# A change to a kernel

A Trainium2 kernel in Tile. Each change is traced through the code before it is run; then its result is given, and at the end why.

## The inputs

From the reference program:

~~~python
D_MODEL = 1024
BATCH = 1
SEQ = 1024
DEPTH = 1
N_META = 16
D_MIX = D_MODEL
D_ATTN = D_MIX // 2
D_CONV = D_MIX - D_ATTN
ATTN_HEADS = 4
HEAD_DIM = D_ATTN // (2 * ATTN_HEADS)
V_HEAD_DIM = 2 * HEAD_DIM
ROPE_DIM = HEAD_DIM // 4
ROPE_THETA = 500000.0
CONV_WIDTH = 31
D_FF = 4 * D_MODEL
Q_BLOCK = 128
EPS = 1e-6
N_Q_COLS = ATTN_HEADS * 2 * HEAD_DIM
N_K_COLS = ATTN_HEADS * 2 * HEAD_DIM
N_V_COLS = ATTN_HEADS * V_HEAD_DIM
N_C_COLS = 2 * D_CONV
D_IN = N_Q_COLS + N_K_COLS + N_V_COLS + N_C_COLS
kernel_name = "hymba_diffattn_conformer_hybrid"
_drawn_inputs = setup_inputs
def setup_inputs(seed: int = 0) -> dict:
    key = jax.random.key(seed)
    ks = jax.random.split(key, 20)
    f = jnp.float32
    n = lambda k, shape, s: (jax.random.normal(k, shape, f) * s).astype(f)
    return {
        "x": n(ks[0], (BATCH, SEQ, D_MODEL), 1.0),
        "meta_tokens": n(ks[1], (N_META, D_MODEL), 1.0),
        "norm1_gain": 1.0 + n(ks[2], (DEPTH, D_MODEL), 0.02),
        "w_in": n(ks[3], (DEPTH, D_MODEL, D_IN), D_MODEL ** -0.5),
        "q_norm_gain": 1.0 + n(ks[4], (DEPTH, HEAD_DIM), 0.02),
        "k_norm_gain": 1.0 + n(ks[5], (DEPTH, HEAD_DIM), 0.02),
        "lambda_q1": n(ks[6], (DEPTH, HEAD_DIM), 0.1),
        "lambda_k1": n(ks[7], (DEPTH, HEAD_DIM), 0.1),
        "lambda_q2": n(ks[8], (DEPTH, HEAD_DIM), 0.1),
        "lambda_k2": n(ks[9], (DEPTH, HEAD_DIM), 0.1),
        "subln_gain": 1.0 + n(ks[10], (DEPTH, V_HEAD_DIM), 0.02),
        "conv_w": n(ks[11], (DEPTH, CONV_WIDTH, D_CONV), CONV_WIDTH ** -0.5),
        "conv_b": n(ks[12], (DEPTH, D_CONV), 0.02),
        "conv_ln_gain": 1.0 + n(ks[13], (DEPTH, D_CONV), 0.02),
        "conv_ln_bias": n(ks[14], (DEPTH, D_CONV), 0.02),
        "w_out": n(ks[15], (DEPTH, D_MIX, D_MODEL), D_MIX ** -0.5),
        "norm2_gain": 1.0 + n(ks[16], (DEPTH, D_MODEL), 0.02),
        "w_up": n(ks[17], (DEPTH, D_MODEL, D_FF), D_MODEL ** -0.5),
        "w_down": n(ks[18], (DEPTH, D_FF, D_MODEL), D_FF ** -0.5),
    }
def setup_inputs(seed=0):
    import zlib
    import numpy as np
    out = dict(_drawn_inputs(seed))
    spreads = {}
    factors = {'norm1_gain': 2.851,
     'q_norm_gain': 6.126,
     'k_norm_gain': 5.251,
     'lambda_q1': 4.294,
     'lambda_k2': 8.0,
     'subln_gain': 5.054,
     'conv_b': 4.123,
     'conv_ln_gain': 6.486,
     'conv_ln_bias': 7.658,
     'norm2_gain': 3.51}
    for name, (base, spread) in spreads.items():
        noise = np.random.default_rng([zlib.crc32(name.encode()), seed]).standard_normal(out[name].shape)
        drawn = base * np.exp(spread * noise) if base else spread * noise
        out[name] = __import__('jax').numpy.asarray(drawn.astype(out[name].dtype))
    for name, factor in factors.items():
        out[name] = (out[name] * factor).astype(out[name].dtype)
    return out
~~~

## The kernel

This version passes the check below. Parts that the changes do not touch are left out, as marked.

~~~python
import math
from contextlib import ExitStack
import concourse.bass as bass
import concourse.tile as tile
from concourse import mybir
from concourse.masks import make_identity
from concourse._compat import with_exitstack
F32 = mybir.dt.float32
F32R = mybir.dt.float32r
BF16 = mybir.dt.bfloat16
AF = mybir.ActivationFunctionType
ALU = mybir.AluOpType
AX = mybir.AxisListType
P = 128
D = 1024
NT = 8
NMETA = 16
# ... lines 18 to 24 stand in the diff
NSLOT = 7
MASKED = -1e30
LATER = -200000
# ... lines 28 to 33 stand in the diff
    tc: tile.TileContext,
    x: bass.AP,
    meta: bass.AP,
    w_in: bass.AP,
    q_gain: bass.AP,
    k_gain: bass.AP,
    lams: bass.AP,
    cols: bass.AP,
    taps: bass.AP,
    rope: bass.AP,
    ngains: bass.AP,
    w_out: bass.AP,
    w_up: bass.AP,
    w_down: bass.AP,
    out: bass.AP,
):
    nc = tc.nc
    V, S, T, G = nc.vector, nc.scalar, nc.tensor, nc.gpsimd
    cp = ctx.enter_context(tc.tile_pool(name="cp", bufs=1))
# ... lines 53 to 61 stand in the diff
        return sp.tile(shape, dt, tag="tmp", name=name, bufs=4)
# ... lines 63 to 69 stand in the diff
    ident = cp.tile([P, P], F32, tag="ident", name="ident")
    make_identity(nc, ident)
    identb = cp.tile([P, P], BF16, tag="identb", name="identb")
    V.tensor_copy(identb, ident)
    maskb = cp.tile([P, P], BF16, tag="maskb", name="maskb")
    G.memset(maskb, 0.0)
    G.affine_select(out=maskb, in_=maskb, compare_op=ALU.is_ge, fill=MASKED, base=0,
# ... lines 77 to 100 stand in the diff
                for hf in range(2)]
    wpool = [None]
    wp_a = tc.tile_pool(name="wp_a", bufs=3, reuse_waits="tile")
    wpool[0] = wp_a.__enter__()
    cv_pool = tc.tile_pool(name="cv_pool", bufs=1, side="right", reuse_waits="tile")
    cvp = cv_pool.__enter__()
    xm = cp.tile([P, 2, 8, NMETA], F32R, tag="xm", name="xm")
    mraw = slot([NMETA, D], F32, "mraw")
    nc.sync.dma_start(mraw, meta)
    xs = [slot([P, 4, D], F32, f"xs{g}") for g in range(2)]
    for t in range(2):
        nc.sync.dma_start(xs[0][:, t, :], x[t * P:(t + 1) * P, :])
    gains = cp.tile([P, 2, 8], F32, tag="gains", name="gains")
    nc.sync.dma_start(gains, ngains)
    xT = []
    for c in range(4):
        xT.append(slot([P, 2, 8, 260], F32R, f"xT{c}"))
    def xcol(t):
        return 4 + P * (t % 2)
    def norm_tile(src, parts, dst):
        ss = small([P, 1], "ss")
# ... lines 122 to 129 stand in the diff
                k = hf * 4 + q
                T.transpose(bank[:, q, :parts], src[:, k * P:(k + 1) * P], ident[:parts, :parts])
            dst(hf, bank)
    def meta_dst(hf, bank):
        split(xm[:, 0, 4 * hf:4 * hf + 4, :], xm[:, 1, 4 * hf:4 * hf + 4, :], bank[:, :, :NMETA])
    norm_tile(mraw, NMETA, meta_dst)
# ... lines 136 to 139 left out
    def x_tile(t):
        def tok_dst(hf, bank):
            c0 = xcol(t)
            split(xT[t // 2][:, 0, 4 * hf:4 * hf + 4, c0:c0 + P],
                  xT[t // 2][:, 1, 4 * hf:4 * hf + 4, c0:c0 + P], bank)
        norm_tile(xs[t // 4][:, t % 4, :], P, tok_dst)
    x_tile(0)
    x_tile(1)
    wu = [load_in(3)]
    for t in range(2, 8):
        nc.sync.dma_start(xs[t // 4][:, t % 4, :], x[t * P:(t + 1) * P, :])
    for t in range(2, 8):
# ... lines 152 to 182 stand in the diff
    V.tensor_tensor(out=lpr, in0=lraw[:, 0:2, :], in1=lraw[:, 2:4, :], op=ALU.mult)
    lsum = cp.tile([P, 2], F32, tag="lsum", name="lsum")
    V.tensor_reduce(lsum, lpr, axis=AX.X, op=ALU.add)
    lexp = cp.tile([P, 2], F32, tag="lexp", name="lexp")
    S.activation(lexp, lsum, AF.Exp)
# ... lines 188 to 205 stand in the diff
        T.matmul(ps, st[1], mv[0], start=False, stop=last)
    for jp in range(2):
# ... lines 208 to 214 stand in the diff
            pu = []
            for ag in range(2):
                ps = pa.tile([P, 512], F32, tag="mm", name="pu")[:, :260]
                f0 = 256 * jj + P * ag
                for k in range(8):
                    wk = w[k // 4]
                    three(ps, (wk[:, 0, k % 4, f0:f0 + P], wk[:, 1, k % 4, f0:f0 + P]),
                          (xT[c][:, 0, k, :], xT[c][:, 1, k, :]), k == 0, k == 7)
# ... lines 223 to 236 stand in the diff
            else:
                c0 = xcol(t)
                st = (xT[t // 2][:, 0, k, c0:c0 + P], xT[t // 2][:, 1, k, c0:c0 + P])
            wk = w[k // 4]
            three(ps, st, (wk[:, 0, k % 4, :], wk[:, 1, k % 4, :]), k == 0, k == 7)
        return ps
    def sumsq(ps, n):
        ss = small([P, 8], "ss8")
        for g in range(8):
            junk = sp.tile([P, HD], BF16, tag="junk", name="junk3", bufs=2)
            S.activation(junk[:n], ps[:, g * HD:(g + 1) * HD], AF.Square, accum_out=ss[:n, g:g + 1])
        return ss
    def rope_inplace(v, tab, tt, n):
        m1 = tmp([P, 2, 8, 16], F32, "rot")
        for ab in range(2):
            V.tensor_tensor(out=m1[:n, ab], in0=v[:, :, 0:16],
                            in1=tab[:n, tt, ab, :].unsqueeze(1).broadcast_to([n, 8, 16]), op=ALU.mult)
        V.tensor_tensor(out=v[:, :, 0:8], in0=m1[:n, 0, :, 0:8], in1=m1[:n, 1, :, 8:16], op=ALU.add)
# ... lines 255 to 275 stand in the diff
            ktf = kt.bitcast(F32).rearrange("p h b d -> p (h b d)")
# ... lines 277 to 347 stand in the diff
        qt_lo = qt[:, 256:384].rearrange("p (c d) -> p c d", c=2)
        S.activation(qt_dup, qsrc.unsqueeze(2).broadcast_to([P, 2, 2, HD]), AF.Copy)
        V.tensor_tensor(out=qt_lo, in0=qsrc, in1=qt_dup[:, :, 0, :].bitcast(F32), op=ALU.subtract)
        qtf = qt.bitcast(F32)
# ... lines 352 to 363 stand in the diff
            kt = kst[h // 2][:, 2 * (h % 2) + c, :]
            rows = slice(64 * c, 64 * c + 64)
            lsum_ = l0s[:, i, h:h + 1] if c == 0 else l1
            def score(ps, k0, k1):
                diag = k1 == nkeys
                T.matmul(ps, uq[:, c, :], kt[:, k0:k1], start=True, stop=False)
                T.matmul(ps, uq[rows, 2, :], kt[rows, k0:k1], start=False, stop=not diag)
                if diag:
                    T.matmul(ps[:, k1 - k0 - P:k1 - k0], identb, maskb, start=False, stop=True)
            sps = pb.tile([P, 1024], F32, tag="s", name="sps")
            lead = 0
            mx = small([P, 2], "mx", 4)
# ... lines 376 to 382 stand in the diff
            if nmain <= 512:
                base = 0
                score(sps[:, 0:nmain], lead, nkeys)
            else:
                hfw = nmain // 2
                base = 512 - hfw
                score(sps[:, base:512], lead, lead + hfw)
                score(sps[:, 512:512 + hfw], lead + hfw, nkeys)
            smain = sps[:, base:base + nmain]
            V.tensor_reduce(mx[:, 0:1], smain, axis=AX.X, op=ALU.max)
            if lead:
                V.tensor_tensor(out=mx[:, 0:1], in0=mx[:, 0:1], in1=mx[:, 1:2], op=ALU.max)
            V.scalar_tensor_tensor(bias, mx[:, 0:1], -1.0, r8[:, i, g:g + 1], ALU.mult, ALU.mult)
            S.activation(pt[:, c, lead:nkeys], smain, AF.Exp, bias=bias[:, 0:1], scale=r8[:, i, g:g + 1],
                         accum_out=lsum_)
            if lead:
                le = small([P, 1], "le")
                S.activation(pt[:, c, 0:lead], msp, AF.Exp, bias=bias[:, 0:1], scale=r8[:, i, g:g + 1],
                             accum_out=le)
                V.tensor_tensor(out=lsum_, in0=lsum_, in1=le, op=ALU.add)
# ... lines 403 to 447 stand in the diff
        for h in range(NH):
            T.transpose(bank[:, h, :], osb[:, h, :], ident)
        mt = ma[i // 4]
        cs = slice((i % 4) * P, (i % 4) * P + P)
# ... lines 452 to 459 stand in the diff
        else:
            ps = pool.tile([P, 512], F32, tag="mm", name="po")
        cs = slice((t % 4) * P, (t % 4) * P + P)
        src = m[t // 4]
        for e in range(4):
            three(ps, (src[:, 0, e, cs], src[:, 1, e, cs]), (w[:, 0, e, :], w[:, 1, e, :]), e == 0, e == 3)
        return ps
# ... lines 467 to 521 stand in the diff
        cs = slice((t % 4) * P, (t % 4) * P + P)
        if t % 4 == 3:
            hn[t // 4] = [slot([P, 2, 4, 512], F32R, f"hn{t // 4}{kf}") for kf in range(2)]
        ss = small([P, 1], "ss")
# ... lines 526 to 543 stand in the diff
    def load_up(b):
        return [load_half(w_up[512 * hf:512 * hf + 512, 512 * b:512 * b + 512], f"wup{hf}",
                          gains[:, 1, 4 * hf:4 * hf + 4]) for hf in range(2)]
    def load_down(b):
        return [load_half(w_down[512 * b:512 * b + 512, 512 * nh:512 * nh + 512], f"wdn{nh}",
                          pool=aux if nh else None) for nh in range(2)]
    wup = load_up(0)
    wdn = load_down(0)
# ... lines 552 to 558 stand in the diff
                for k in range(8):
                    w = wup[k // 4]
                    mv = hn[c][k // 4]
                    three(ps, (w[:, 0, k % 4, f * P:(f + 1) * P], w[:, 1, k % 4, f * P:(f + 1) * P]),
                          (mv[:, 0, k % 4, :], mv[:, 1, k % 4, :]), k == 0, k == 7)
                r = tmp([P, 512], F32, "r")
                S.activation(r, ps, AF.Relu)
                V.tensor_tensor(out=r, in0=r, in1=r, op=ALU.mult)
                split(dst[:, 0, f, :], dst[:, 1, f, :], r)
# ... lines 568 to 570 left out
        for t in reversed(range(NT)):
            hv = h2[t // 4][:, t % 4, :]
            src = at[t // 4]
            cs = slice((t % 4) * P, (t % 4) * P + P)
            for nh in range(2):
                ps = pcm.tile([P, 512], F32, tag="mm", name="pd")
                for f in range(4):
                    three(ps, (src[:, 0, f, cs], src[:, 1, f, cs]), (wdn[nh][:, 0, f, :], wdn[nh][:, 1, f, :]),
                          f == 0, f == 3)
                hs = hv[:, 512 * nh:512 * nh + 512]
                V.tensor_tensor(out=hs, in0=hs, in1=ps, op=ALU.add)
                if b == NB - 1:
                    nc.sync.dma_start(out[t * P:(t + 1) * P, 512 * nh:512 * nh + 512], hs)
        wdn = nwdn
def kernel(**inputs):
# ... lines 586 to 589 left out
    w_in = f["w_in"][0]
# ... lines 591 to 597 left out
    wu = w_in[:, 1536:].reshape(D, 2, 4, P).transpose(0, 2, 1, 3).reshape(D, 1024)
    w_all = np.concatenate([w_in[:, :1536], wu], axis=1)
    ngains = np.stack([f["norm1_gain"][0].reshape(8, P).T, f["norm2_gain"][0].reshape(8, P).T], axis=1)
    cols = np.zeros((P, 4, 4), np.float32)
    for n, name in enumerate(("conv_b", "conv_ln_gain", "conv_ln_bias")):
        cols[:, :, n] = f[name][0].reshape(4, P).T
    cols[:, 0, 3] = f["subln_gain"][0]
    taps = f["conv_w"][0].reshape(TAPS, 4, P).transpose(2, 1, 0)
    arrs = [
        ("x", f["x"][0]),
        ("meta", f["meta_tokens"]),
        ("w_in", w_all),
# ... lines 610 to 616 left out
        ("w_out", f["w_out"][0]),
        ("w_up", f["w_up"][0]),
        ("w_down", f["w_down"][0]),
    ]
    nc = bacc.Bacc("TRN2", target_bir_lowering=False, num_devices=1, dynamic_dma_scratch_size=512)
    arrays, args = {}, []
    for name, a in arrs:
        a = np.ascontiguousarray(a)
# ... lines 625 to 631 stand in the diff
~~~

## The check

Each version is built for the chip and then run in the instruction-level simulator with its race detector on. The run must end, and the outputs must be finite and agree with the reference within bounds. A version can fail by a data race, a semaphore race, a deadlock, NaN or inf, wrong values, a read of memory that it has not written, or a refusal by the build. The simulator fills memory that was never written with NaN and refuses most reads of bytes that still belong to an earlier tile. Tile gives a tile its slot at its first write; tiles of one tag take their slots in the order in which the code first writes them, while other ready work may be reordered; a deadlock over slots is found when the kernel is built.

## Change 1, to the kernel above

~~~diff
--- before.py
+++ after.py
@@ -18,7 +18,6 @@
 NPOS = NMETA + NT * P
 NH = 4
 HD = 64
-LAG = 14
 TAPS = 31
 NF = 4096
 EPS = 1e-6
@@ -28,6 +27,21 @@
 LOOK = 2
 UQB = 3
 FIN = 2
+VPOS = 4
+SPOS = 6
+APOS = 1
+CACT = [-4] * 4 + [-1, -1, 0, 0]
+VBANK = "xsxsxxxxx"
+C0 = 2
+CS = 1.0
+W0 = 17
+AOUT = (21, 21, 22, 23, 24, 25, 26, 27, 28, 29, 31, 32)
+KLAG = 1
+KACT = False
+YD = 3
+CSP = 1
+BLAG = 1
+PRI = -150
 @with_exitstack
 def hybrid_layer_kernel(
     ctx: ExitStack,
@@ -53,9 +67,9 @@
     sp = ctx.enter_context(tc.tile_pool(name="sp", bufs=3))
     big = ctx.enter_context(tc.tile_pool(name="big", bufs=NSLOT))
     dr = ctx.enter_context(tc.tile_pool(name="dr", bufs=1, space=bass.MemoryType.DRAM))
+    trp = ctx.enter_context(tc.tile_pool(name="trp", bufs=2, space=bass.MemoryType.PSUM))
     ps_a = tc.tile_pool(name="ps_a", bufs=6, space=bass.MemoryType.PSUM, reuse_waits="tile")
     pa = ps_a.__enter__()
-    tr = [pa, "tr", 2]
     def slot(shape, dt, name):
         return big.tile(shape, dt, tag="slot", name=name)
     def tmp(shape, dt, name):
@@ -63,7 +77,8 @@
     def small(shape, name, bufs=2):
         return sp.tile(shape, F32, tag=name, name=name, bufs=bufs)
     def tr_bank(name):
-        return tr[0].tile([P, 4, P], F32, tag=tr[1], name=name, bufs=tr[2])
+        return trp.tile([P, 4, P], F32, tag="tr", name=name)
+    RS = G
     warm = cp.tile([P, 1], F32, tag="warm", name="warm")
     G.memset(warm, 0.0)
     S.activation(warm, warm, AF.Exp)
@@ -77,24 +92,27 @@
                     pattern=[[-1, P]], channel_multiplier=1)
     mhalf = cp.tile([P, 8], F32, tag="mhalf", name="mhalf")
     G.memset(mhalf, -0.5)
-    def rsqrt_of(dst, ss, scale, n, parts=P):
-        ms = small([P, 8], "ms", 4)
-        G.tensor_scalar(ms[:parts, :n], ss, scale, EPS, ALU.mult, ALU.add)
-        G.tensor_tensor(out=dst, in0=ms[:parts, :n], in1=mhalf[:parts, :n], op=ALU.pow)
+    def rsqrt_of(dst, ss, eps):
+        parts, n = ss.shape
+        ms = small([P, 8], "ms", 4)[:parts, :n]
+        RS.tensor_scalar(ms, ss, eps, None, ALU.add)
+        G.tensor_tensor(out=dst, in0=ms, in1=mhalf[:parts, :n], op=ALU.pow)
     def split(hi, lo, src):
         S.activation(hi, src, AF.Copy)
         V.tensor_tensor(out=lo, in0=src, in1=hi.bitcast(F32), op=ALU.subtract)
+    def load_row(w, src, k, gain=None):
+        raw = sp.tile([P, 512], F32, tag="raw", name="raw", bufs=4)
+        nc.sync.dma_start(raw, src[k * P:(k + 1) * P, :])
+        if gain is None:
+            split(w[:, 0, k, :], w[:, 1, k, :], raw)
+        else:
+            g = gain[:, k:k + 1]
+            S.activation(w[:, 0, k, :], raw, AF.Identity, scale=g)
+            V.scalar_tensor_tensor(w[:, 1, k, :], raw, g, w[:, 0, k, :].bitcast(F32), ALU.mult, ALU.subtract)
     def load_half(src, name, gain=None, pool=None):
         w = (pool or wpool[0]).tile([P, 2, 4, 512], F32R, tag="slot", name=name)
         for k in range(4):
-            raw = sp.tile([P, 512], F32, tag="raw", name="raw", bufs=4)
-            nc.sync.dma_start(raw, src[k * P:(k + 1) * P, :])
-            if gain is None:
-                split(w[:, 0, k, :], w[:, 1, k, :], raw)
-            else:
-                g = gain[:, k:k + 1]
-                S.activation(w[:, 0, k, :], raw, AF.Identity, scale=g)
-                V.scalar_tensor_tensor(w[:, 1, k, :], raw, g, w[:, 0, k, :].bitcast(F32), ALU.mult, ALU.subtract)
+            load_row(w, src, k, gain)
         return w
     def load_in(g):
         return [load_half(w_in[512 * hf:512 * hf + 512, 512 * g:512 * g + 512], f"w{g}{hf}", gains[:, 0, 4 * hf:4 * hf + 4])
@@ -122,8 +140,8 @@
         junk = sp.tile([P, D], BF16, tag="tmp", name="junk", bufs=4)
         S.activation(junk[:parts, :], src, AF.Square, accum_out=ss[:parts])
         rs = small([P, 1], "rs")
-        rsqrt_of(rs[:parts], ss[:parts], 1.0 / D, 1, parts)
-        V.tensor_scalar(src, src, rs[:parts, 0:1], None, ALU.mult)
+        rsqrt_of(rs[:parts], ss[:parts], D * EPS)
+        V.tensor_scalar(src, src, rs[:parts, 0:1], D ** 0.5, ALU.mult, ALU.mult)
         for hf in range(2):
             bank = tr_bank("xtr")
             for q in range(4):
@@ -152,31 +170,35 @@
         x_tile(t)
     cvec = cp.tile([P, 4, 4], F32, tag="cvec", name="cvec")
     nc.sync.dma_start(cvec, cols)
-    cw = cp.tile([P, 4, TAPS], F32, tag="cw", name="cw")
+    cw = cvp.tile([P, 4, TAPS], F32, tag="cw", name="cw")
     nc.sync.dma_start(cw, taps)
     V.tensor_scalar(cw, cw, 0.5, None, ALU.mult)
     lnh = cp.tile([P, 2, 4], F32, tag="lnh", name="lnh")
     V.tensor_scalar(lnh[:, 0, :], cvec[:, :, 1], 0.5, None, ALU.mult)
     V.tensor_scalar(lnh[:, 1, :], cvec[:, :, 2], 0.5, None, ALU.mult)
     gsub = cp.tile([P, 1], F32, tag="gsub", name="gsub")
-    V.tensor_scalar(gsub, cvec[:, 0, 3:4], 1.0 - 0.2, None, ALU.mult)
+    V.tensor_scalar(gsub, cvec[:, 0, 3:4], (1.0 - 0.2) * P ** 0.5, None, ALU.mult)
     gq = tmp([P, HD], F32, "gq")
     gk = tmp([P, HD], F32, "gk")
     nc.sync.dma_start(gq, q_gain.partition_broadcast(P))
     nc.sync.dma_start(gk, k_gain.partition_broadcast(P))
     rtab = tmp([P, 9, 2, 8], F32, "rtab")
     nc.sync.dma_start(rtab, rope)
-    qtab = cp.tile([P, 9, 2, 16], F32, tag="qtab", name="qtab")
-    ktab = cp.tile([P, 9, 2, 16], F32, tag="ktab", name="ktab")
+    tab_pool = tc.tile_pool(name="tab_pool", bufs=1, side="right", reuse_waits="tile")
+    tbp = tab_pool.__enter__()
+    qtab = tbp.tile([P, 9, 2, 16], F32, tag="qtab", name="qtab")
+    ktab = tbp.tile([P, 9, 2, 16], F32, tag="ktab", name="ktab")
     for tab, g in ((qtab, gq), (ktab, gk)):
         for half in range(2):
             gh = g[:, 8 * half:8 * half + 8].unsqueeze(1).broadcast_to([P, 9, 8])
             V.tensor_tensor(out=tab[:, :, 0, 8 * half:8 * half + 8], in0=rtab[:, :, 0, :], in1=gh, op=ALU.mult)
             V.tensor_tensor(out=tab[:, :, 1, 8 * half:8 * half + 8], in0=rtab[:, :, 1, :], in1=gh, op=ALU.mult)
         V.tensor_scalar(tab[:, :, 1, 8:16], tab[:, :, 1, 8:16], -1.0, None, ALU.mult)
+    V.tensor_scalar(qtab, qtab, HD ** 0.5, None, ALU.mult)
     gqk = cp.tile([P, HD], F32, tag="gqk", name="gqk")
     V.memset(gqk, 1.0)
     V.tensor_tensor(out=gqk[:, 16:], in0=gq[:, 16:], in1=gk[:, 16:], op=ALU.mult)
+    V.tensor_scalar(gqk[:, 16:], gqk[:, 16:], HD ** 0.5, None, ALU.mult)
     lraw = tmp([P, 4, HD], F32, "lraw")
     nc.sync.dma_start(lraw, lams.partition_broadcast(P))
     lpr = tmp([P, 2, HD], F32, "lpr")
@@ -188,18 +210,47 @@
     nlam = cp.tile([P, 1], F32, tag="nlam", name="nlam")
     V.tensor_tensor(out=nlam, in0=lexp[:, 1:2], in1=lexp[:, 0:1], op=ALU.subtract)
     V.tensor_scalar(nlam, nlam, -(0.8 - 0.6 * math.exp(-0.3 * 0)), None, ALU.add)
-    acc = []
-    def cvt(n, name):
-        return cvp.tile([P, NPOS], F32, tag="cv", name=name, bufs=6)[:, :n]
-    def conv(j, hb):
-        a = cvt(D, f"acc{j}")
-        acc.append(a)
+    NK = NPOS // 2
+    KO = NMETA // 2
+    csum = cvp.tile([P, 4, 15], F32, tag="csum", name="csum")
+    V.tensor_tensor(out=csum, in0=cw[:, :, 30:1:-2], in1=cw[:, :, 29::-2], op=ALU.add)
+    cb2 = cvp.tile([P, 4], F32, tag="cb2", name="cb2")
+    V.tensor_scalar(cb2, cvec[:, :, 0], 2.0, None, ALU.mult)
+    yt = cvp.tile([P, 4, NPOS], F32, tag="yt", name="yt")
+    def fir(dst, src, k0, tap, n, bias, ka, kb):
+        if bias is None:
+            S.activation(dst[:, ka - k0:kb - k0], src[:, ka:kb], AF.Copy, scale=tap(0))
+        else:
+            S.activation(dst[:, ka - k0:kb - k0], src[:, ka:kb], AF.Identity, bias=bias, scale=tap(0))
+        for d in range(1, n):
+            lo = max(ka, d)
+            o = dst[:, lo - k0:kb - k0]
+            V.scalar_tensor_tensor(o, src[:, lo - d:kb - d], tap(d), o, ALU.mult, ALU.add)
+    cab = {}
+    def conv_taps(j, ka, kb, which):
+        hb = yt[:, j, :].rearrange("p (s k) -> p s k", s=2)
+        def even(d):
+            return cw[:, j, TAPS - 1 - 2 * d:TAPS - 2 * d]
+        def odd(d):
+            return cw[:, j, TAPS - 2 - 2 * d:TAPS - 1 - 2 * d]
+        def both(d):
+            return csum[:, j, d:d + 1] if d < 15 else even(d)
         with tc.high_priority(offset=LATER):
-            S.activation(a, hb[:, TAPS - 1 - LAG:], AF.Identity, bias=cvec[:, j, 0:1], scale=cw[:, j, TAPS - 1:TAPS])
-            for w in range(TAPS - 2, -1, -1):
-                lo = max(0, LAG - w)
-                o = a[:, lo:]
-                V.scalar_tensor_tensor(o, hb[:, lo + w - LAG:w - LAG + D], cw[:, j, w:w + 1], o, ALU.mult, ALU.add)
+            if ka == 0:
+                cab[j] = [cvp.tile([P, NK - KO + o], F32, tag=n, name=n) for n, o in (("ca", 0), ("cb", 1), ("cc", 0))]
+            ca, cb, cc = cab[j]
+            if "a" in which:
+                fir(ca, hb[:, 0, :], KO, even, 16, cvec[:, j, 0:1], max(ka, KO), kb)
+            if "b" in which:
+                fir(cb, hb[:, 1, :], KO - 1, odd, 15, None, max(ka, KO - 1), kb)
+            if "c" in which:
+                xs_ = cvp.tile([P, NK], F32, tag="cx", name="cx")
+                V.tensor_tensor(out=xs_, in0=hb[:, 0, :], in1=hb[:, 1, :], op=ALU.add)
+                fir(cc, xs_, KO, both, 16, cb2[:, j:j + 1], KO, NK)
+                y = yt[:, j, 0:D].rearrange("p (k s) -> p k s", s=2)
+                V.tensor_tensor(out=y[:, :, 0], in0=ca, in1=cb[:, 0:NK - KO], op=ALU.add)
+                V.tensor_tensor(out=cc, in0=cc, in1=ca, op=ALU.subtract)
+                V.tensor_tensor(out=y[:, :, 1], in0=cc, in1=cb[:, 1:], op=ALU.subtract)
     def three(ps, st, mv, first, last):
         T.matmul(ps, st[0], mv[0], start=first, stop=False)
         T.matmul(ps, st[0], mv[1], start=False, stop=False)
@@ -208,7 +259,6 @@
         if jp == 1:
             wu.append(load_in(4))
         w = wu[jp]
-        hb = [cvt(NPOS, f"hb{2 * jp + jj}") for jj in range(2)]
         order = [(0, 0), (0, 1)] if jp == 0 else []
         order += [(c, jj) for jj in range(2) for c in range(4) if (c, jj) not in order]
         for c, jj in order:
@@ -223,14 +273,20 @@
                 pu.append(ps)
             th = tmp([P, 260], F32, "th")
             S.activation(th, pu[1], AF.Tanh, scale=0.5)
-            for n0, n1, c0 in ((4, 260, NMETA + 256 * c), (0, 4, 4 * c)):
-                V.scalar_tensor_tensor(hb[jj][:, c0:c0 + n1 - n0], th[:, n0:n1], 1.0, pu[0][:, n0:n1],
-                                       ALU.add, ALU.mult)
-            if c == 3:
-                conv(2 * jp + jj, hb[jj])
-    def proj(w, t):
+            for n0, n1, k0 in ((4, 260, KO + P * c), (0, 4, 2 * c)):
+                dst = yt[:, 2 * jp + jj, :].rearrange("p (s k) -> p k s", s=2)[:, k0:k0 + (n1 - n0) // 2, :]
+                V.scalar_tensor_tensor(dst, th[:, n0:n1].rearrange("p (k s) -> p k s", s=2), 1.0,
+                                       pu[0][:, n0:n1].rearrange("p (k s) -> p k s", s=2), ALU.add, ALU.mult)
+            j = 2 * jp + jj
+            if j == 0 and c == CSP:
+                conv_taps(0, 0, KO + P * (CSP + 1), "ab")
+            if j == 0 and c == 3 and CSP < 3:
+                conv_taps(0, KO + P * (CSP + 1), NK, "abc")
+            elif c == 3 and j > 0:
+                conv_taps(j, 0, NK, "abc")
+    def proj(w, t, bank=None):
         n = NMETA if t is None else P
-        ps = pa.tile([P, 512], F32, tag="mm", name="pq")[:n, :]
+        ps = (pa.tile([P, 512], F32, tag="mm", name="pq") if bank is None else bank)[:n, :]
         for k in range(8):
             if t is None:
                 st = (xm[:, 0, k, :], xm[:, 1, k, :])
@@ -255,21 +311,30 @@
         V.tensor_tensor(out=v[:, :, 8:16], in0=m1[:n, 0, :, 8:16], in1=m1[:n, 1, :, 0:8], op=ALU.add)
     wk_ = load_in(1)
     kst = [slot([P, 4, NPOS], F32R, f"kst{hp}") for hp in range(2)]
-    for tt in range(9):
-        t = None if tt == 0 else tt - 1
+    kpend = []
+    kn_pool = tc.tile_pool(name="kn_pool", bufs=2, side="right", reuse_waits="tile")
+    knp = kn_pool.__enter__()
+    def k_front(tt):
         n = NMETA if tt == 0 else P
-        c0 = 0 if tt == 0 else NMETA + P * t
-        ps = proj(wk_, t)
+        ps = proj(wk_, None if tt == 0 else tt - 1)
         ss = sumsq(ps, n)
         rk = small([P, 8], "rk")
-        rsqrt_of(rk[:n], ss[:n], 1.0 / HD, 8, n)
-        kn = cvp.tile([P, 512], F32, tag="kn", name="kn", bufs=2)[:n]
+        rsqrt_of(rk[:n], ss[:n], HD * EPS)
+        kn = knp.tile([P, 512], F32, tag="kn", name="kn", bufs=KLAG + 1)[:n]
         kv = kn.rearrange("p (g d) -> p g d", d=HD)
-        V.tensor_tensor(out=kv, in0=ps.rearrange("p (g d) -> p g d", d=HD),
-                        in1=rk[:n].unsqueeze(2).broadcast_to([n, 8, HD]), op=ALU.mult)
+        if KACT:
+            for g in range(8):
+                S.activation(kv[:, g, :], ps[:, g * HD:(g + 1) * HD], AF.Identity, scale=rk[:n, g:g + 1])
+        else:
+            V.tensor_tensor(out=kv, in0=ps.rearrange("p (g d) -> p g d", d=HD),
+                            in1=rk[:n].unsqueeze(2).broadcast_to([n, 8, HD]), op=ALU.mult)
         rope_inplace(kv, ktab, tt, n)
+        return tt, kn
+    def k_back(tt, kn):
+        n = NMETA if tt == 0 else P
+        c0 = 0 if tt == 0 else NMETA + P * (tt - 1)
         for hp in range(2):
-            kt = cvp.tile([P, 2, 4, HD], F32R, tag="kt", name="kt", bufs=2)[:n]
+            kt = knp.tile([P, 2, 4, HD], F32R, tag="kt", name="kt", bufs=2)[:n]
             src = kn.rearrange("p (a h c d) -> p a h c d", a=2, h=2, c=2)[:, hp]
             split(kt[:, :, 0::3, :], kt[:, :, 1:3, :], src)
             bank = tr_bank("ktr")
@@ -277,71 +342,72 @@
             for q in range(4):
                 T.transpose(bank[:, q, :n], ktf[:, q * P:(q + 1) * P], ident[:n, :n])
             S.activation(kst[hp][:, :, c0:c0 + n], bank[:, :, :n], AF.Copy)
+    for tt in range(9 + KLAG):
+        if tt < 9:
+            kpend.append(k_front(tt))
+        if tt >= KLAG:
+            k_back(*kpend.pop(0))
+    kn_pool.__exit__(None, None, None)
     wq_ = load_in(0)
     qs = slot([P, NT, 512], F32, "qs")
     r8 = cp.tile([P, NT, 8], F32, tag="r8", name="r8")
     for t in range(NT):
         ps = proj(wq_, t)
         ss = sumsq(ps, P)
-        rsqrt_of(r8[:, t, :], ss, 1.0 / HD, 8)
-        G.tensor_scalar(r8[:, t, :], r8[:, t, :], HD ** -0.5, None, ALU.mult)
+        rsqrt_of(r8[:, t, :], ss, HD * EPS)
         qv = qs[:, t, :].rearrange("p (g d) -> p g d", d=HD)
         V.tensor_tensor(out=qv, in0=ps.rearrange("p (g d) -> p g d", d=HD),
                         in1=gqk.unsqueeze(1).broadcast_to([P, 8, HD]), op=ALU.mult)
         V.tensor_tensor(out=qv[:, :, 0:1], in0=qv[:, :, 0:1], in1=qv[:, :, 0:1], op=ALU.max)
         rope_inplace(qv, qtab, t + 1, P)
     wv_ = load_in(2)
-    vs = []
-    for t in range(NT):
-        ps = proj(wv_, t)
-        if t % 4 == 0:
-            vs.append(slot([P, 4, NH, 2, P], F32R, f"vs{t // 4}"))
-        dst = vs[t // 4][:, t % 4]
-        split(dst[:, :, 0, :], dst[:, :, 1, :], ps.rearrange("p (h e) -> p h e", h=NH))
-    ps = proj(wv_, None)
-    wp_a.__exit__(None, None, None)
-    at_pool = tc.tile_pool(name="at_pool", bufs=2, reuse_waits="tile")
-    ap = at_pool.__enter__()
-    vm = ap.tile([NMETA, NH, 2, P], F32R, tag="vm", name="vm", bufs=1)
-    split(vm[:, :, 0, :], vm[:, :, 1, :], ps.rearrange("p (h e) -> p h e", h=NH))
+    vs, mc = [], []
     ps_a.__exit__(None, None, None)
+    tab_pool.__exit__(None, None, None)
     ps_b = tc.tile_pool(name="ps_b", bufs=2, space=bass.MemoryType.PSUM, reuse_waits="tile")
     pb = ps_b.__enter__()
-    tr[:] = [pb, "tr", 2]
-    cn = slot([P, NT, 512], F32, "cn")
-    for t in range(NT):
+    st_pool = tc.tile_pool(name="st_pool", bufs=1, side="right", reuse_waits="tile")
+    stp = st_pool.__enter__()
+    def xbank(name):
+        return pb.tile([P, 4, P], F32, tag="x", name=name, bufs=2).rearrange("p a b -> p (a b)")
+    def vbank(t):
+        if VBANK[t] == "x":
+            return xbank("pv")
+        return pb.tile([P, 1024], F32, tag="s", name="pv")[:, :512]
+    def conv_norm(t):
+        cs = slice(t * P, (t + 1) * P)
         bank = tr_bank("ctr")
         for j in range(4):
-            T.transpose(bank[:, j, :], acc[j][:, t * P:(t + 1) * P], ident)
-        ct = cn[:, t, :]
-        S.activation(ct, bank.rearrange("p a b -> p (a b)"), AF.Copy)
+            T.transpose(bank[:, j, :], yt[:, j, cs], ident)
+        flat = bank.rearrange("p a b -> p (a b)")
         st6 = small([P, 6], "st6")
-        V.bn_stats(st6, ct)
+        V.bn_stats(st6, flat)
         mv = small([P, 2], "mv")
         V.bn_aggr(mv, st6)
         rs = small([P, 1], "rs")
-        rsqrt_of(rs, mv[:, 1:2], 1.0, 1)
-        V.tensor_scalar(ct, ct, mv[:, 0:1], rs[:, 0:1], ALU.subtract, ALU.mult)
-    cv_pool.__exit__(None, None, None)
-    aux = ctx.enter_context(tc.tile_pool(name="aux", bufs=2, side="right", reuse_waits="tile"))
-    mc = []
-    for hf in range(2):
-        mc.append((aux if hf else big).tile([P, 2, 4, 512], F32R, tag="slot", name=f"mc{hf}"))
-        for j in range(4):
-            bank = tr_bank("ctr2")
-            for q in range(4):
-                T.transpose(bank[:, q, :], cn[:, 4 * hf + q, j * P:(j + 1) * P], ident)
-            flat = bank.rearrange("p a b -> p (a b)")
-            y = tmp([P, 512], F32, "y")
+        rsqrt_of(rs, mv[:, 1:2], EPS)
+        V.tensor_scalar(yt[:, :, cs], bank, mv[:, 0:1], rs[:, 0:1], ALU.subtract, ALU.mult)
+    def conv_act(hf, j):
+        if j == 0:
+            mc.append(slot([P, 2, 4, 512], F32R, f"mc{hf}"))
+        bank = tr_bank("ctr2")
+        for q in range(4):
+            t = 4 * hf + q
+            T.transpose(bank[:, q, :], yt[:, j, t * P:(t + 1) * P], ident)
+        flat = bank.rearrange("p a b -> p (a b)")
+        y = tmp([P, 512], F32, "y")
+        if j < YD:
+            V.tensor_scalar(y, flat, lnh[:, 0, j:j + 1], lnh[:, 1, j:j + 1], ALU.mult, ALU.add)
+        else:
             S.activation(y, flat, AF.Identity, bias=lnh[:, 1, j:j + 1], scale=lnh[:, 0, j:j + 1])
-            th = tmp([P, 512], F32, "th2")
-            S.activation(th, y, AF.Tanh)
-            V.scalar_tensor_tensor(y, th, 1.0, y, ALU.add, ALU.mult)
-            split(mc[hf][:, 0, j, :], mc[hf][:, 1, j, :], y)
+        th = tmp([P, 512], F32, "th2")
+        S.activation(th, y, AF.Tanh)
+        V.scalar_tensor_tensor(y, th, 1.0, y, ALU.add, ALU.mult)
+        split(mc[hf][:, 0, j, :], mc[hf][:, 1, j, :], y)
     ma = [None, None]
     l0s = small([P, NT, NH], "l0s", bufs=1)
     state = {}
-    def qstack(i, h):
+    def qstack(i, h, pool=None):
         qt = sp.tile([P, 384], F32R, tag="raw", name="qt", bufs=4)
         qsrc = qs[:, i, h * P:(h + 1) * P].rearrange("p (c d) -> p c d", c=2)
         qt_dup = qt[:, 0:256].rearrange("p (c b d) -> p c b d", c=2, b=2)
@@ -352,12 +418,13 @@
         bank = pb.tile([P, 4, P], F32, tag="x", name="qtr", bufs=2)
         for q in range(3):
             T.transpose(bank[:, q, :], qtf[:, q * P:(q + 1) * P], ident)
-        uq = ap.tile([P, 3, P], F32R, tag="uq", name="uq", bufs=UQB)
+        uq = pool.tile([P, 3, P], F32R, tag="uq0", name="uq0") if pool else ap.tile([P, 3, P], F32R, tag="uq", name="uq", bufs=UQB)
         S.activation(uq, bank[:, 0:3, :], AF.Copy)
-        return uq
-    def scores(i, h, uq):
+        return uq, bank
+    def scores(i, h, uq, bank, pool=None):
         nkeys = NMETA + P * (i + 1)
-        pt = ap.tile([P, 2, NPOS], F32, tag="pt", name="pt", bufs=3)
+        pt = (pool.tile([P, 2, NPOS], F32, tag="pt0", name="pt0") if pool
+              else ap.tile([P, 2, NPOS], F32, tag="pt", name="pt", bufs=3))
         l1 = small([P, 1], "l1", 4)
         for c in range(2):
             g = 2 * h + c
@@ -376,7 +443,7 @@
             bias = small([P, 1], "bias", 4)
             if nkeys > 1024:
                 lead = NMETA
-                msp = tr_bank("msp")[:, 0, :NMETA]
+                msp = bank[:, 3, NMETA * c:NMETA * c + NMETA]
                 score(msp, 0, NMETA)
                 V.tensor_reduce(mx[:, 1:2], msp, axis=AX.X, op=ALU.max)
             nmain = nkeys - lead
@@ -403,45 +470,46 @@
         return pt, l1
     def mix(i, h, pt, l1):
         nkeys = NMETA + P * (i + 1)
-        if h == 0:
-            state["osb"] = tmp([P, NH, P], F32, "osb")
-            state["oss"] = small([P, NH], "oss")
-            if i in (7, 3):
-                ma[i // 4] = slot([P, 2, NH, 512], F32R, f"ma{i // 4}")
-        osb, oss = state["osb"], state["oss"]
         rc = small([P, 1], "rc")
         V.reciprocal(rc, l1)
         V.scalar_tensor_tensor(rc, l0s[:, i, h:h + 1], nlam[:, 0:1], rc, ALU.mult, ALU.mult)
         a = pt[:, 0, 0:nkeys]
         V.scalar_tensor_tensor(a, pt[:, 1, 0:nkeys], rc[:, 0:1], a, ALU.mult, ALU.add)
         u = ap.tile([P, 2, 9, P], F32R, tag="u", name="u")
-        hi, lo = u[:, 0], u[:, 1]
-        blocks = [(0, NMETA)] + [(NMETA + P * b, P) for b in range(i + 1)]
-        ops = pb.tile([P, 4, P], F32, tag="x", name="ops", bufs=2).rearrange("p a b -> p (a b)")[:, :256]
         groups = [[0]] + [list(range(b, min(b + 4, i + 2))) for b in range(1, i + 2, 4)]
         for grp in groups:
-            n = blocks[grp[0]][1]
             bank = tr_bank("atr")
+            n = NMETA if grp[0] == 0 else P
             for q, b in enumerate(grp):
-                k0, w = blocks[b]
-                T.transpose(bank[:w, q, :], a[:, k0:k0 + w], ident)
+                k0 = NMETA + P * (b - 1) if b else 0
+                T.transpose(bank[:n, q, :], a[:, k0:k0 + n], ident)
             b0, b1 = grp[0], grp[-1] + 1
-            split(hi[:n, b0:b1, :], lo[:n, b0:b1, :], bank[:n, :b1 - b0, :])
-            for b in grp:
-                vb = (vm if b == 0 else vs[(b - 1) // 4][:, (b - 1) % 4])[:, h]
-                T.matmul(ops, hi[:n, b, :], vb.rearrange("p a e -> p (a e)"), start=b == 0, stop=False)
-                T.matmul(ops[:, 0:P], lo[:n, b, :], vb[:, 0, :], start=False, stop=b == i + 1)
+            split(u[:n, 0, b0:b1, :], u[:n, 1, b0:b1, :], bank[:n, :b1 - b0, :])
+        return u
+    def values(i, h, u):
+        if h == 0:
+            state["osb"] = tmp([P, NH, P], F32, "osb")
+            state["oss"] = small([P, NH], "oss")
+        osb, oss = state["osb"], state["oss"]
+        ops = pb.tile([P, 4, P], F32, tag="x", name="ops", bufs=2).rearrange("p a b -> p (a b)")[:, :256]
+        for b in range(i + 2):
+            n = P if b else NMETA
+            vb = (vs[(b - 1) // 4][:, (b - 1) % 4] if b else vm)[:, h]
+            T.matmul(ops, u[:n, 0, b, :], vb.rearrange("p a e -> p (a e)"), start=b == 0, stop=False)
+            T.matmul(ops[:, 0:P], u[:n, 1, b, :], vb[:, 0, :], start=False, stop=b == i + 1)
         ob = ap.tile([P, P], F32, tag="ob", name="ob")
         S.activation(ob, ops[:, P:2 * P], AF.Copy)
         V.tensor_tensor(out=osb[:, h, :], in0=ops[:, 0:P], in1=ob, op=ALU.add)
         S.activation(ob, osb[:, h, :], AF.Square, accum_out=oss[:, h:h + 1])
     def finish(i, osb, oss):
+        if i % 4 == 3:
+            ma[i // 4] = (aux if i == 7 else big).tile([P, 2, NH, 512], F32R, tag="slot", name=f"ma{i // 4}")
         r0 = small([P, NH], "r0")
         V.reciprocal(r0, l0s[:, i, :])
         V.tensor_tensor(out=oss, in0=oss, in1=r0, op=ALU.mult)
         V.tensor_tensor(out=oss, in0=oss, in1=r0, op=ALU.mult)
         sr = small([P, NH], "sr")
-        rsqrt_of(sr, oss, 1.0 / P, NH)
+        rsqrt_of(sr, oss, P * EPS)
         V.tensor_tensor(out=sr, in0=sr, in1=r0, op=ALU.mult)
         V.tensor_tensor(out=osb, in0=osb, in1=sr.unsqueeze(2).broadcast_to([P, NH, P]), op=ALU.mult)
         bank = tr_bank("otr")
@@ -452,8 +520,12 @@
         S.activation(mt[:, 0, :, cs], bank, AF.Identity, scale=gsub[:, 0:1])
         V.scalar_tensor_tensor(mt[:, 1, :, cs], bank, gsub[:, 0:1], mt[:, 0, :, cs].bitcast(F32),
                                ALU.mult, ALU.subtract)
-    def wout(e, nh):
-        return load_half(w_out[512 * e:512 * e + 512, 512 * nh:512 * nh + 512], f"wo{e}{nh}", pool=aux)
+    def wout(e, nh, rows):
+        if 0 in rows:
+            pool = aux if e == 1 or nh == 0 else big
+            state[e, nh] = pool.tile([P, 2, 4, 512], F32R, tag="slot", name=f"wo{e}{nh}")
+        for k in rows:
+            load_row(state[e, nh], w_out[512 * e:512 * e + 512, 512 * nh:512 * nh + 512], k)
     def half_out(pool, m, w, t):
         if pool is pb:
             ps = pb.tile([P, 4, P], F32, tag="x", name="po", bufs=2).rearrange("p a b -> p (a b)")
@@ -467,55 +539,85 @@
     cvo = {}
     def conv_out(t, nh):
         if t == NT - 1:
-            state["woc"] = wout(1, nh)
-        ps = half_out(pb, mc, state["woc"], t)
+            wout(1, nh, range(4))
+        ps = half_out(pb, mc, state[1, nh], t)
+        xr = sp.tile([P, 512], F32, tag="raw", name="xr", bufs=4)
+        nc.sync.dma_start(xr, x[t * P:(t + 1) * P, 512 * nh:512 * nh + 512])
         st = tmp([P, 512], F32, "cvo")
-        S.activation(st, ps, AF.Copy)
+        V.tensor_tensor(out=st, in0=xr, in1=ps, op=ALU.add)
         cvo[t, nh] = dr.tile([P, 512], F32, tag=f"cvo{t}{nh}", name=f"cvo{t}{nh}")
         nc.sync.dma_start(cvo[t, nh], st)
     h2 = [None, None]
-    def attn_out(pool, t):
-        if t % 4 == 3:
-            h2[t // 4] = slot([P, 4, D], F32, f"h2{t // 4}")
-        for nh in range(2):
-            hs = h2[t // 4][:, t % 4, 512 * nh:512 * nh + 512]
-            nc.sync.dma_start(hs, x[t * P:(t + 1) * P, 512 * nh:512 * nh + 512])
-            cr = sp.tile([P, 512], F32, tag="raw", name="cr", bufs=4)
-            nc.sync.dma_start(cr, cvo[t, nh])
-            ps = half_out(pool, ma, state["woa"][nh], t)
-            V.tensor_tensor(out=hs, in0=hs, in1=cr, op=ALU.add)
-            V.tensor_tensor(out=hs, in0=hs, in1=ps, op=ALU.add)
+    def attn_out(pool, t, nh):
+        if t % 4 == 3 and nh == 0:
+            h2[t // 4] = (big if t == 7 else aux).tile([P, 4, D], F32, tag="slot", name=f"h2{t // 4}")
+        hs = h2[t // 4][:, t % 4, 512 * nh:512 * nh + 512]
+        nc.sync.dma_start(hs, cvo[t, nh])
+        ps = half_out(pool, ma, state[0, nh], t)
+        V.tensor_tensor(out=hs, in0=hs, in1=ps, op=ALU.add)
+    uqs, pend = [], []
+    for t in range(NT):
+        ps = proj(wv_, t, vbank(t))
+        if t % 4 == 0:
+            vs.append(slot([P, 4, NH, 2, P], F32R, f"vs{t // 4}"))
+        dst = vs[t // 4][:, t % 4]
+        pv = ps.rearrange("p (h e) -> p h e", h=NH)
+        split(dst[:, :, 0, :], dst[:, :, 1, :], pv)
+        if t == VPOS:
+            for tt in range(NT):
+                conv_norm(tt)
+        if t == SPOS:
+            uqs.append(qstack(7, 0, stp))
+            pend.append(scores(7, 0, *uqs.pop(0), stp))
+        for k in range(8):
+            if CACT[k] == t - 10:
+                conv_act(k // 4, k % 4)
+    psm = proj(wv_, None, vbank(NT))
+    wp_a.__exit__(None, None, None)
+    at_pool = tc.tile_pool(name="at_pool", bufs=2, reuse_waits="tile")
+    ap = at_pool.__enter__()
+    vm = ap.tile([NMETA, NH, 2, P], F32R, tag="vm", name="vm", bufs=1)
+    split(vm[:, :, 0, :], vm[:, :, 1, :], psm.rearrange("p (h e) -> p h e", h=NH))
     units = [(i, h) for i in reversed(range(NT)) for h in range(NH)]
-    fill = [(conv_out, t, nh) for nh in range(2) for t in reversed(range(NT))]
-    fill_at = {n: fill[n - 2:n - 1] for n in range(2, 18)}
-    uqs, pend, done = [], [], []
-    for n in range(-LOOK, len(units)):
-        m = n + LOOK + 1
-        for m in ([m] if n > -LOOK else [0, m]):
+    fill_at = {}
+    for k, (t, nh) in enumerate([(t, nh) for nh in range(2) for t in reversed(range(NT))]):
+        fill_at.setdefault(C0 + int(k * CS), []).append((conv_out, t, nh))
+    for k in range(8):
+        fill_at.setdefault(W0 + k // 2, []).append((wout, 0, k // 4, [k % 4]))
+    for k, n in enumerate(AOUT):
+        fill_at.setdefault(n, []).append((attn_out, pb, 7 - k // 2, k % 2))
+    mixed, done, aux = [], [], None
+    for n in range(-LOOK, len(units) + BLAG):
+        for m in ([n + LOOK + 1] if n > -LOOK else [1]):
             if m < len(units):
                 uqs.append(qstack(*units[m]))
-        if n + LOOK < len(units):
-            pend.append(scores(*units[n + LOOK], uqs.pop(0)))
+        if 0 < n + LOOK < len(units):
+            pend.append(scores(*units[n + LOOK], *uqs.pop(0)))
+        for k in range(8):
+            if CACT[k] == n:
+                conv_act(k // 4, k % 4)
+        if n == APOS:
+            st_pool.__exit__(None, None, None)
+            cv_pool.__exit__(None, None, None)
+            aux = ctx.enter_context(tc.tile_pool(name="aux", bufs=2, side="right", reuse_waits="tile"))
         if n < 0:
             continue
-        i, h = units[n]
-        mix(i, h, *pend.pop(0))
-        if h == NH - 1:
-            done.append((n + FIN, i, state["osb"], state["oss"]))
-        if done and (n >= done[0][0] or n == len(units) - 1):
-            finish(*done.pop(0)[1:])
-        with tc.high_priority(offset=-150):
+        if n < len(units):
+            mixed.append(mix(*units[n], *pend.pop(0)))
+        if n >= BLAG:
+            i, h = units[n - BLAG]
+            values(i, h, mixed.pop(0))
+            if h == NH - 1:
+                done.append((n + FIN, i, state["osb"], state["oss"]))
+            if done and (n >= done[0][0] or n - BLAG == len(units) - 1):
+                finish(*done.pop(0)[1:])
+        with tc.high_priority(offset=PRI):
             for f, *a in fill_at.get(n, []):
                 f(*a)
-            if n == 18:
-                state["woa"] = [wout(0, nh) for nh in range(2)]
-            if n in (19, 22, 25, 28):
-                attn_out(pb, 7 - (n - 19) // 3)
     at_pool.__exit__(None, None, None)
     ps_b.__exit__(None, None, None)
     wpool[0] = ctx.enter_context(tc.tile_pool(name="wp_b", bufs=3, reuse_waits="tile"))
     pcm = ctx.enter_context(tc.tile_pool(name="ps_c", bufs=6, space=bass.MemoryType.PSUM, reuse_waits="tile"))
-    tr[:] = [pcm, "tr", 2]
     hn = [None, None]
     def norm2(t):
         hv = h2[t // 4][:, t % 4, :]
@@ -526,18 +628,23 @@
         junk = sp.tile([P, D], BF16, tag="tmp", name="junk2", bufs=4)
         S.activation(junk, hv, AF.Square, accum_out=ss)
         rs = small([P, 1], "rs")
-        rsqrt_of(rs, ss, 1.0 / D, 1)
+        rsqrt_of(rs, ss, D * EPS)
         for kf in range(2):
             xn = tmp([P, 512], F32, "xn")
-            V.tensor_scalar(xn, hv[:, 512 * kf:512 * kf + 512], rs[:, 0:1], None, ALU.mult)
+            V.tensor_scalar(xn, hv[:, 512 * kf:512 * kf + 512], rs[:, 0:1], D ** 0.5, ALU.mult, ALU.mult)
             bank = tr_bank("htr")
             for q in range(4):
                 T.transpose(bank[:, q, :], xn[:, q * P:(q + 1) * P], ident)
             dst = hn[t // 4][kf]
             split(dst[:, 0, :, cs], dst[:, 1, :, cs], bank)
-    for t in (3, 2, 1, 0):
-        attn_out(pcm, t)
-        norm2(t + 4)
+    late = [(7 - k // 2, k % 2) for k in range(len(AOUT), 16)]
+    for t in (7, 6, 5, 4):
+        norm2(t)
+        for _ in range(2):
+            if late and t < 7:
+                attn_out(pcm, *late.pop(0))
+    for a in late:
+        attn_out(pcm, *a)
     for t in (3, 2, 1, 0):
         norm2(t)
     NB = NF // 512
@@ -552,7 +659,7 @@
     for b in range(NB):
         at = [None, None]
         for c in (1, 0):
-            dst = (big if c else aux).tile([P, 2, 4, 512], F32R, tag="slot", name=f"at{c}")
+            dst = big.tile([P, 2, 4, 512], F32R, tag="slot", name=f"at{c}")
             at[c] = dst
             for f in range(4):
                 ps = pcm.tile([P, 512], F32, tag="mm", name="pf")
@@ -625,7 +732,7 @@
         arrays[f"in_{name}"] = a
         args.append(nc.dram_tensor(f"in_{name}", a.shape, mybir.dt.from_np(a.dtype), kind="ExternalInput").ap())
     args.append(nc.dram_tensor("out_0", (NT * P, D), F32, kind="ExternalOutput").ap())
-    with tile.TileContext(nc) as tc:
+    with tile.TileContext(nc, schedule_with_timeline_sim=True) as tc:
         hybrid_layer_kernel(tc, *args)
     r = run_bass_kernel_spmd(nc, [arrays], core_ids=[0])
     return r.results[0]["out_0"].reshape(1, NT * P, D)
~~~

### Trace

1. Hunks in order.
 - Constants: `LAG` goes; `CSP = 1`, `KLAG`, `BLAG`, `AOUT` and others arrive.
 - PSUM: `trp` (2 banks) replaces the `tr` tag of `pa`/`pb`/`pcm`.
 - `rsqrt_of(dst, ss, eps)` drops its scale; the factor moves to `D ** 0.5`, `qtab`, `gqk` and `gsub`.
 - `load_row` is factored out. `cw` moves to `cvp`; `tab_pool` holds `qtab` and `ktab`.
 - Conv: `acc`/`hb` tiles become one `yt` [P,4,1040] plus `ca`, `cb`, `cc`, `cx`; `conv_taps` is a two-phase fast FIR, called in pieces.
 - K loop: `k_front`/`k_back` with `kn_pool`.
 - V loop: moved after `ps_b` opens, with conv norm, `conv_act` and the first scores inside.
 - `msp` moves into the `qtr` bank; `mix` is split into `mix` and `values`.
 - Output: `xr` is added before `cvo`; `aux` opens at n = 1; `ma`, `h2`, `wo` and `at` change pool. The tail of norms changes order.
 - `TileContext` gets `schedule_with_timeline_sim=True`.

2. Scales. Is any factor lost? `rsqrt(ss + D*EPS) * D**0.5` equals `rsqrt(ss/D + EPS)`. For q, the old `rsqrt(ss/64+EPS) * 64**-0.5` equals the new `r8`. For k a factor 8 is missing; it enters once per column, through `V.tensor_scalar(qtab, qtab, HD ** 0.5, ...)` for columns 0 to 15 and `gqk[:, 16:]` for the rest. `gsub` takes `P ** 0.5`. The conv variance gets plain `EPS`. The algebra closes. The Pool operands `ss` and `ms` are all SBUF, so the Trainium skill's ban on GpSimd touching PSUM is kept.

3. PSUM. `trp` 2 + `ps_a` 6 = 8 banks. In `ps_b`: `s` is [P,1024] F32, 2 banks times 2 bufs, `x` 2 banks; 4 + 2 + 2 = 8. `ps_c` 6 + 2 = 8. Each fits 8 banks.

4. `msp = bank[:, 3, NMETA * c:...]` uses `start=True` in the bank that held the three q transposes. Does it damage them? The Trainium skill (PSUM) states that the first matmul clears bits and not data, and columns 384 up are disjoint from 0:384. The c = 0 group is finished before the c = 1 group starts. Closed.

5. FIR algebra. The old tap is `hb[p + w - 30] * cw[w]` at position p = t + 16. With p = 2k, even lags 2d use `cw[30-2d]` on stream s=0 at k-d; odd lags 2d+1 use `cw[29-2d]` on s=1 at k-1-d. `cb` starts at k = 7, so `cb[:, 0:NK - KO]` is k-1 and `cb[:, 1:]` is k. `cc` minus `ca` minus `cb` leaves the odd outputs with bias 2b - b = b. `csum` has 15 entries from 30..2 and 29..1. The algebra closes if the whole stream is present.

6. Is the stream present when the taps run? The writer is
 `for n0, n1, k0 in ((4, 260, KO + P * c), (0, 4, 2 * c))`.
 With KO = 8:
 - c = 0: k 8..135 and meta k 0..1.
 - c = 1: k 136..263 and meta k 2..3.
 - c = 2: k 264..391 and meta k 4..5.
 - c = 3: k 392..519 and meta k 6..7.
 The old code had the same layout: `(0, 4, 4 * c)` put four meta columns per chunk at 4c. There the conv ran only at `if c == 3`, when all 16 meta positions existed.

7. Order of calls for jp = 0: `order = [(0, 0), (0, 1)]`, then (1,0), (2,0), (3,0), then (1,1), and so on. At (c=1, jj=0), j = 0 and `if j == 0 and c == CSP` is true, so `conv_taps(0, 0, KO + P * (CSP + 1), "ab")` is traced with kb = 8 + 256 = 264. At that point `yt[:, 0]` holds k 0..3 and k 8..263. k 4..7 is not written.

8. What does that call read?
 - `fir(ca, hb[:, 0, :], 8, even, 16, ..., 8, 264)`: d = 0 reads 8..263, written. d = 1 has lo = 8 and reads `src[:, 7:263]`, which contains k = 7. d = 2 reads from 6, d = 3 from 5, d = 4 from 4. All touch missing elements.
 - `fir(cb, hb[:, 1, :], 7, odd, 15, None, 7, 264)`: the first instruction, the Copy activation, reads `src[:, 7:264]`, so k = 7 is in its input at once.
 - d = 15 in `ca`: lo = 15, reads from k = 0; still crosses 4..7.

9. Could `tc.high_priority(offset=LATER)` save it by running the taps after c = 3? The reads are traced before the c = 2 and c = 3 writes of k 4..7, so those writes are WAR successors of the reads. Priority reorders ready work only; it cannot put a read behind a write that depends on it. The reads come first on every schedule.

10. Could other code have filled these bytes? `yt` is one `cvp` tile with a single allocation; its only other writers are the `y` outputs in part "c", which run for j = 0 only in the second call at c = 3, and the later norm. No memset of `yt` is printed. The second call starts at ka = 264, so `ca` and `cb` for k 8..22 are never recomputed. The right-side pool `cv_pool` opens before any other printed right-side pool, so nothing suggests earlier data there. The chunk layout of `xT` itself is partly in left-out lines, but the destination indices are printed and decide this.

11. Slots of `big` (7). `mraw`, `xs0`, `xs1`, `xT0..3` fill it. `kst0`, `kst1` and `qs` take the first three. `vs0` waits for `xT0`, released after `proj(wv_, 1)`, which uses an `s` bank and does not wait for `vs0`. `vs1` takes `xT1` after t = 3, `mc0` at t = 6 takes `xT2`, `mc1` takes `xT3`. Then `wo01` (n = 19) and `h2[1]` (n = 21) find slots free: `mc1` is last read by `conv_out` at n = 13, `mc0` at n = 17. `ma0` (n = 22) finds one too, with `vs1` last used for i = 4 at n = 16. No cycle.

12. `aux` (2): `wo10` at n = 2, `ma1` at n = 6, `wo11` at n = 10 after `wo10` ends at n = 9, `wo00` at n = 17 after the last `conv_out`, `h2[0]` at n = 28 after `ma1`'s last use at n = 27. No cycle. On the right side, `kn_pool` leaves before `tab_pool`, and `st_pool` before `cv_pool`, so the nesting holds.

13. Build risks that could come first: `cw[:, :, 29::-2]` is a negative step and `AF.Copy` takes a pointer scale. The Trainium skill does not say that either is refused; negative steps appear in its Vector mode conditions as step ±1. The SBUF total is not formed here. These stay open but small.

14. Weighing. The certain fault is the early partial convolution for j = 0: meta elements k 4..7 of `yt` are read with c = 2 and c = 3 still to come. It is met early, before attention. The simulator's fill there is NaN, so the same fault could be reported as NaN in `cb`, but the read of unwritten memory comes first. A build refusal is the only thing likely to precede it. The forecast is a failure by a read of unwritten memory.

Verdict before the run: it reads memory that it has not written, or goes out of bounds (chance of passing: 4 in 100).

### Result

The version read memory that it had not written, or went out of bounds.

~~~text
RuntimeError: Attempt to read data for sbuf tensor yt_401 (id: 83) accessed memory that's partially uninitialized
~~~

## Trying a fix

Steps 7 and 8 found it: `yt_401` is `yt`, partially uninitialized at k 4..7 when `conv_taps` runs at `c == CSP`. Outputs below `KO + 15` = 23 must wait for c = 3; the early call can keep 23..263, with `cab` allocated just once.

~~~diff
--- before.py
+++ after.py
@@ -237,5 +237,5 @@
             return csum[:, j, d:d + 1] if d < 15 else even(d)
         with tc.high_priority(offset=LATER):
-            if ka == 0:
+            if j not in cab:
                 cab[j] = [cvp.tile([P, NK - KO + o], F32, tag=n, name=n) for n, o in (("ca", 0), ("cb", 1), ("cc", 0))]
             ca, cb, cc = cab[j]
@@ -280,6 +280,7 @@
             j = 2 * jp + jj
             if j == 0 and c == CSP:
-                conv_taps(0, 0, KO + P * (CSP + 1), "ab")
+                conv_taps(0, KO + 15, KO + P * (CSP + 1), "ab")
             if j == 0 and c == 3 and CSP < 3:
+                conv_taps(0, 0, KO + 15, "ab")
                 conv_taps(0, KO + P * (CSP + 1), NK, "abc")
             elif c == 3 and j > 0:
~~~

The early `ca` piece reads k 8..263 and the early `cb` piece 9..263, all written. At c = 3 the pieces up to 22 and from 264 complete both tiles, with no overlap, before part "c". No space is added, only 31 short instructions. The build already passed once; the remaining risk is a later fault in attention or the output that the first one hid, or changed scheduling. A pass is likelier than not. Chance of passing: 77 in 100.

The patched version passed the check.

The run confirms that holding the low outputs of `j == 0` until c = 3 closes the fault; it was not run on a chip. It is a cure: the early call stays, and `ca` at k 8..22 and `cb` at k 7..22 wait for c = 3. "Outputs below `KO + 15` = 23 must wait" is false for `cb` at k = 22, which reads from k = 8. The `CSP < 3` guard remains to mend: with `CSP = 3`, part "c" would be skipped for `j == 0`.

## Why change 1 failed

The rule comes from the message and the stated check: most reads, those of `fir` here among them, must cover written bytes only. Before the change each convolution ran only under `if c == 3`, after the last meta group of its stream was in place.

By the code a chip would be harmed (not run): stale bytes enter `ca` for k 8..22 and `cb` for k 7..21, and nothing recomputes them.

The trace in hindsight. The forecast was right, by the real cause. Steps 6 to 8 decided it, and steps 9 and 10 correctly ruled out rescue by priority or by another writer. The run started, so step 13's doubts about a build refusal are settled: the negative step in `csum`, the pointer scale with `AF.Copy` and the SBUF total. The slot walks of steps 11 and 12 likewise met no deadlock at build. The patched version ran to an output within bounds, which also supports the algebra of steps 2 and 5 and the shared bank of step 4.

To carry over. When a computation is split so that its first part runs before the producer loop ends, list which index ranges each producer trip has written, the small side group included, and compare them with the whole index range that each tap of the early part reads. The lowest index alone can mislead: the tap d = 15 of `ca` starts at k = 0, which is written, and still crosses the gap at k 4..7.
